# A change to a kernel

A Trainium2 kernel in Tile. Each change is traced through the code before it is run; then its result is given, and at the end why.

## The inputs

From the reference program:

~~~python
D_MODEL = 1024
BATCH = 1
SEQ = 512
DEPTH = 1
HG_HEADS = 4
HG_HD = 128
HG_WIDTH = HG_HEADS * HG_HD
HG_CHUNK = 64
NSA_HEADS = 8
NSA_KV_HEADS = 2
NSA_HD = 64
NSA_GROUP = NSA_HEADS // NSA_KV_HEADS
NSA_WIDTH = NSA_HEADS * NSA_HD
NSA_KV_WIDTH = NSA_KV_HEADS * NSA_HD
N_BRANCH = 3
CMP_BLOCK = 32
CMP_STRIDE = 16
CMP_HIDDEN = 256
SLC_BLOCK = 64
SLC_TOPK = 16
SLC_Q_CHUNK = 64
WIN = 512
WIN_Q_BLOCK = 128
MIX_WIDTH = HG_WIDTH + NSA_WIDTH
ROPE_DIM = NSA_HD // 4
ROPE_THETA = 500000.0
D_FF = 2816
CONV_W = 3
EPS = 1e-6
NEG = -1e30
IN_SIZES = [HG_WIDTH] * 4 + [NSA_WIDTH] + [NSA_KV_WIDTH] * 6 + [N_BRANCH * NSA_HEADS]
IN_COLS = sum(IN_SIZES)
kernel_name = "hymba_hgrn2_nsa_convffn_adaln"
_drawn_inputs = setup_inputs
def setup_inputs(seed: int = 0) -> dict:
    key = jax.random.key(seed)
    ks = jax.random.split(key, 24)
    f32 = jnp.float32
    def nrm(k, shape, s):
        return jax.random.normal(k, shape, f32) * s
    return {
        "x": nrm(ks[0], (BATCH, SEQ, D_MODEL), 1.0),
        "c": nrm(ks[1], (BATCH, D_MODEL), 1.0),
        "positions": (jnp.arange(SEQ, dtype=jnp.int32)[None]
                      + jax.random.randint(ks[2], (BATCH, 1), 0, 4096, dtype=jnp.int32)),
        "w_ada": nrm(ks[3], (DEPTH, D_MODEL, 6 * D_MODEL), D_MODEL ** -0.5),
        "b_ada": nrm(ks[4], (DEPTH, 6 * D_MODEL), 0.02),
        "norm1_g": 1.0 + nrm(ks[5], (DEPTH, D_MODEL), 0.02),
        "w_in": nrm(ks[6], (DEPTH, D_MODEL, IN_COLS), D_MODEL ** -0.5),
        "lb_logits": nrm(ks[7], (DEPTH + 1, HG_WIDTH), 1.0),
        "hg_norm_g": 1.0 + nrm(ks[8], (DEPTH, HG_HD), 0.02),
        "q_norm_g": 1.0 + nrm(ks[9], (DEPTH, NSA_HD), 0.02),
        "k_norm_g": 1.0 + nrm(ks[10], (DEPTH, N_BRANCH, NSA_HD), 0.02),
        "pe_cmp": nrm(ks[11], (DEPTH, 2, CMP_BLOCK, NSA_HD), 0.02),
        "w_cmp1": nrm(ks[12], (DEPTH, 2, CMP_BLOCK * NSA_HD, CMP_HIDDEN), (CMP_BLOCK * NSA_HD) ** -0.5),
        "w_cmp2": nrm(ks[13], (DEPTH, 2, CMP_HIDDEN, NSA_HD), CMP_HIDDEN ** -0.5),
        "w_out": nrm(ks[14], (DEPTH, MIX_WIDTH, D_MODEL), MIX_WIDTH ** -0.5),
        "norm2_g": 1.0 + nrm(ks[15], (DEPTH, D_MODEL), 0.02),
        "w_up": nrm(ks[16], (DEPTH, D_MODEL, 2 * D_FF), D_MODEL ** -0.5),
        "conv_w": nrm(ks[17], (DEPTH, CONV_W, 2 * D_FF), CONV_W ** -0.5),
        "conv_b": nrm(ks[18], (DEPTH, 2 * D_FF), 0.02),
        "w_down": nrm(ks[19], (DEPTH, D_FF, D_MODEL), D_FF ** -0.5),
    }
def setup_inputs(seed=0):
    import zlib
    import numpy as np
    out = dict(_drawn_inputs(seed))
    spreads = {}
    factors = {'norm1_g': 6.484,
     'hg_norm_g': 8.0,
     'q_norm_g': 8.0,
     'k_norm_g': 8.0,
     'pe_cmp': 64.0,
     'norm2_g': 17.031,
     'conv_b': 19.956}
    for name, (base, spread) in spreads.items():
        noise = np.random.default_rng([zlib.crc32(name.encode()), seed]).standard_normal(out[name].shape)
        drawn = base * np.exp(spread * noise) if base else spread * noise
        out[name] = __import__('jax').numpy.asarray(drawn.astype(out[name].dtype))
    for name, factor in factors.items():
        out[name] = (out[name] * factor).astype(out[name].dtype)
    return out
~~~

## The kernel

This version passes the check below. Parts that the changes do not touch are left out, as marked.

~~~python
from contextlib import ExitStack
import numpy as np
import concourse.bass as bass
import concourse.tile as tile
from concourse import mybir
from concourse._compat import with_exitstack
F32 = mybir.dt.float32
F32R = mybir.dt.float32r
BF16 = mybir.dt.bfloat16
I32 = mybir.dt.int32
U8 = mybir.dt.uint8
AF = mybir.ActivationFunctionType
# ... lines 13 to 21 left out
NFF = FF // P
# ... lines 23 to 29 left out
NJ = NFF // 2
NQ = NJ // 2 + 1
ORDERS = [[(q, e) for q in range(NQ - 2) for e in es] + [(q, e) for e in (0, 1) for q in (NQ - 2, NQ - 1)]
# ... lines 33 to 92 left out
def hybrid_layer_kernel(ctx: ExitStack, tc: tile.TileContext, d: dict, out: bass.AP, dbg=None):
    nc = tc.nc
    ve, sc, gp, pe, sp = nc.vector, nc.scalar, nc.gpsimd, nc.tensor, nc.sync
# ... lines 96 to 129 left out
    def dump(name, ap):
        if dbg is not None:
            o = nc.dram_tensor("dbg_" + name, ap.shape, F32, kind="ExternalOutput").ap()
            sp.dma_start(o, f32(ap))
# ... lines 134 to 144 left out
    out_view = out.rearrange("b (i p) c -> p (b i) c", p=P)
# ... lines 146 to 170 left out
    for a in range(2):
        loads += [load(f"d{'ab'[a]}{q}", [min(2, NJ - 2 * q), D],
                       (slice(None), wd_view[:, 4 * q + a:min(4 * q + a + 3, NFF):2])) for q in range(NQ)]
    for q in range(NQ):
        loads += [load(f"d{n}{q}", [min(2, NJ - 2 * q), 512],
                       (slice(None), wd_view[:, 4 * q + a:min(4 * q + a + 3, NFF):2, 512:D])) for a, n in ((0, "x"), (1, "y"))]
    issued = []
    def issue():
        if len(issued) < len(loads):
# ... lines 180 to 184 left out
            for sl, src in pieces:
                sp.dma_start(raw[sl], src)
# ... lines 187 to 212 left out
    def piece(g=False):
        name, _, _ = loads[taken[0] - 1] if ahead_raw else loads[taken[0]]
        if not ahead_raw:
# ... lines 216 to 218 left out
            elif name.startswith("up"):
                ahead_raw.extend(raw[:, s] for s in range(2))
            elif raw.shape[1] == 4 and raw.shape[2] == 256:
# ... lines 222 to 225 left out
        raw = ahead_raw.pop(0)
        ahead.append(form(raw) if name.startswith("up") else parts(raw, None, g))
    ahead_raw = []
    def next_parts(more=True, g=False):
        if not ahead:
            piece(g)
        w = ahead.pop(0)
# ... lines 233 to 236 left out
    sp.dma_start(crow, d["c"].rearrange("b (k p) -> (b k) p", p=P))
# ... lines 238 to 249 left out
    def load_ada():
        k = len(ada)
        r = []
        for half in range(2):
            t = G([4, 2, P], s="ada")
            for e in range(2):
                sp.dma_start(t[:, :, e], ada_first[:, 4 * half:4 * half + 4, e, k * P:(k + 1) * P])
# ... lines 257 to 259 left out
    def load_x():
        xs.append(G([D], s="x"))
        sp.dma_start(xs[-1], x_view[:, len(xs) - 1])
    raw_f = []
    raw_q = []
    def load_q():
# ... lines 266 to 268 left out
        sp.dma_start(issued[k // 4][:, k % 4], win_view[:, k, 2048:2560])
        raw_q.append(issued[k // 4][:, k % 4])
    def load_f():
# ... lines 272 to 275 left out
        sp.dma_start(raw_f[-1], win_view[:, 2 * k:2 * k + 2, 512:768])
# ... lines 277 to 281 left out
    def load_small():
        sp.dma_start(posi, d["positions"].rearrange("b (i p) -> p (b i)", p=P))
        sp.dma_start(gains[:, 0], d["q_norm_g"][0].partition_broadcast(P))
        sp.dma_start(gains[:, 1:4], d["k_norm_g"][0].partition_broadcast(P))
        sp.dma_start(hgg, d["hg_norm_g"].rearrange("b e -> e b"))
# ... lines 287 to 358 left out
    def ada_col(k):
        t, one = arow.pop(k)
# ... lines 361 to 403 left out
        sc.activation(lbv, lbv, AF.Tanh, scale=0.5)
# ... lines 405 to 444 left out
        sc.activation(co, ang, AF.Sin, scale=0.5)
# ... lines 446 to 481 left out
        sc.activation(sq, xs[i], AF.Square, accum_out=ss1[:, i:i + 1])
# ... lines 483 to 524 left out
    def each(f):
        while True:
            f()
            yield
    steps = {"X": each(load_x), "A": each(load_ada), "Q": each(load_q), "F": each(load_f), "M": each(load_small), "I": each(issue),
             "B": each(lambda: sp.dma_start(cb[:, C_LMASK:], d["consts"][:, C_LMASK:])), "G": each(piece),
             "Z": each(lambda: warm_up(1)), "V": vector_rows(), "T": tables}
# ... lines 532 to 544 left out
    for row in FIRST:
        for step in row.split():
            next(steps[step], None)
# ... lines 548 to 585 left out
    def norm(n):
        (src, st, ct, dup, _, _), r = n
# ... lines 588 to 592 left out
        ve.tensor_tensor(rt.rearrange("p t g (f e) -> p t g f e", f=2), swap,
                         st.rearrange("p t (f e) -> p t f e", f=2).unsqueeze(2).to_broadcast([P, t, g, 2, 8]), ALU.mult)
# ... lines 595 to 601 left out
    def prep(steps):
        for step in steps:
            for f, u in [(w[0], w[1:]) for w in step.split()]:
                if f == "s":
                    units[u] = squares(makers[u[0]](int(u[1])))
                elif f == "r":
                    root(units[u])
                elif f == "n":
                    norm(units[u])
                elif f == "f":
                    units[u][0][4](units[u])
                else:
                    units[u][0][5](units.pop(u))
# ... lines 615 to 622 left out
        sc.activation(th, a, AF.Tanh, scale=0.5)
# ... lines 624 to 630 left out
        sc.activation(th, a, AF.Tanh, scale=0.5)
# ... lines 632 to 724 left out
    sp.dma_start(perow, d["pe_cmp"].rearrange("b v (m r) e -> (b v m) (r e)", r=2))
    for r in range(2):
        sp.dma_start(w2[:, :, r], w2_view[:, 0])
    sp.dma_start(w2[:, :, 2], w2_view[:, 1])
# ... lines 729 to 840 left out
    def expo(u, st):
        i, h, bs = u
        if h is None:
            sc.activation(st, st, AF.Exp)
            return st
        pt, mx = st
# ... lines 847 to 855 left out
    def weigh(u, st):
        i, h, bs = u
        if h is None:
            cmp_norm(i, st)
            return st
        if h % 2 == 0:
            first[0] = st[0]
            return st[0]
        pt, su = st
# ... lines 865 to 868 left out
        for a, p_ in enumerate((first[0], pt)):
            for e, b in enumerate(bs):
# ... lines 871 to 900 left out
    def values(i, h, bs, even, odd):
# ... lines 902 to 904 left out
        for e, b in enumerate(bs):
# ... lines 906 to 910 left out
    def attention(beside):
        us = attn_units()
        n = len(us)
        st = {}
        four = []
        for s in range(n + LAG + VLAG):
            if s < n:
                st[s] = scores(us[s])
            yield
            if 0 <= s - LAG < n:
                st[s - LAG] = flip(us[s - LAG], st[s - LAG])
            if s < n:
                st[s] = expo(us[s], st[s])
            if 0 <= s - 1 < n:
                st[s - 1] = weigh(us[s - 1], st[s - 1])
# ... lines 926 to 929 left out
            if us[v][1] is None:
                cmp_values(us[v][0], st.pop(v))
                continue
            four.append((us[v], st.pop(v)))
# ... lines 934 to 939 left out
            elif len(four) == 2:
# ... lines 941 to 1050 left out
    def hg_value_odd():
# ... lines 1052 to 1056 left out
        def flip_out():
            h, v = vts.pop()
# ... lines 1059 to 1098 left out
    def hg_flip(i):
        on = ons.pop(i)
# ... lines 1101 to 1115 left out
    def ada_load():
        if len(aws) < len(ada_rows):
# ... lines 1118 to 1121 left out
            sp.dma_start(raw, ada_view[:, k, s * D:(s + 1) * D])
            aws.append(raw)
    aw_ = [None]
    def ada_sums():
        for n, (s, k) in enumerate(ada_rows):
# ... lines 1127 to 1139 left out
    def ada_row(s):
        acc = aacc.pop(s)
# ... lines 1142 to 1147 left out
        sp.dma_start(adr[s - 3].rearrange("(g c) -> g c", g=4), row[0:P:32])
    def ada_gate(s, res):
        acc = aacc.pop(s)
# ... lines 1151 to 1155 left out
        for c in range(0, D, 512):
            ps = PS()
            for n, t in enumerate(hls.pop(0)):
# ... lines 1159 to 1172 left out
    def cols_load():
        r = TMP([16, P], tag="acol")
        sp.dma_start(r, adr.rearrange("s (k p) -> (s k) p", p=P))
# ... lines 1176 to 1182 left out
    def ada_last(s, res):
        for q in range(2):
# ... lines 1185 to 1188 left out
            sp.dma_start(acc[0:1], d["b_ada"][:, c0:c0 + 512])
            for k in range(KT):
                raw = raws[:, k % 2]
                sp.dma_start(raw, ada_view[:, k, c0:c0 + 512])
# ... lines 1193 to 1228 left out
    sp.dma_start(gt1, d["b_ada"][0, 2 * D:3 * D].partition_broadcast(P))
# ... lines 1230 to 1256 left out
    for row in ORDER:
        for step in row:
            next(streams[step], None)
# ... lines 1260 to 1271 left out
    def out_sum(i, half):
        cols = slice(half * 512, half * 512 + 512)
        tt = TMP([P, T])
        ve.tensor_tensor(tt, ohs.pop((i, half)), gt1[:, cols], ALU.mult)
        ve.tensor_tensor(x1[i][:, cols], x1[i][:, cols], tt, ALU.add)
        sq = TMP([P, T], tag="sq")
        sc.activation(sq, x1[i][:, cols], AF.Square, accum_out=ss2[:, i, half:half + 1])
# ... lines 1279 to 1287 left out
    def h2_flip(i):
        hx = hxs.pop(i)
        for half in range(2):
            hps[half] = PS()
            for k in range(4):
                kk = half * 4 + k
                pe.transpose(hps[half][:, k * P:(k + 1) * P], hx[:, kk * P:(kk + 1) * P], ident)
    h2t = {}
    def h2_scale(half):
        t = h2t[half] = TMP([P, 4, P], tag="h2t")
        for k in range(4):
            kk = half * 4 + k
            pk = hps[half][:, k * P:(k + 1) * P]
            if half:
                ve.tensor_scalar(t[:, k], pk, a2[:, kk:kk + 1], sh2[:, kk:kk + 1], ALU.mult, ALU.add)
            else:
                sc.activation(t[:, k], pk, AF.Identity, bias=sh2[:, kk:kk + 1], scale=a2[:, kk:kk + 1])
    def h2_split(i):
        if not h2T:
            h2T.extend((G([2, T], F32R, s="h2h"), G([2, T], F32R, s="h2l")) for _ in range(KT // 2))
        sl = slice(i * P, (i + 1) * P)
        for q, (hi, lo) in enumerate(h2T):
            split(hi[:, :, sl], lo[:, :, sl], h2t[q // 2][:, q % 2 * 2:q % 2 * 2 + 2])
    cv = cst.tile([P, 176], F32, name="cv")
    crws = []
    def conv_load():
        cw = d["conv_w"].rearrange("b j (k p) -> (b j k) p", p=P)
        for r in range(2):
            crw = TMP([88, P], tag="crow")
            if r == 0:
                sp.dma_start(crw, cw[0:88])
            else:
                sp.dma_start(crw[0:44], cw[88:132])
                sp.dma_start(crw[44:88], d["conv_b"].rearrange("b (k p) -> (b k) p", p=P))
            crws.append(crw)
    def conv_weights():
        for r, crw in enumerate(crws):
            ps = PS()
            pe.transpose(ps[:, 0:88], crw, ident[0:88, 0:88])
            ve.tensor_copy(cv[:, r * 88:(r + 1) * 88], ps[:, 0:88])
    for i in range(NT):
        x1.append(G([D], s="x1"))
        sp.dma_start(x1[i], x_view[:, i])
    next(gate1)
    hg_mix(0)
    next(gate1)
    hg_mix(1)
    out_mm(0, 0, KN)
    cols_sum(acol)
    hg_flip(0)
    hg_mix(2)
    hg_mix(3)
    out_mm(1, 0, KN)
    for _ in gate1:
        pass
    out_weights("oh", 0, 0)
    out_mm(2, 0, KN)
    hg_flip(1)
    hg_flip(2)
    out_mm(3, 0, KN)
    out_mm(0, 0, KH)
    hg_flip(3)
    out_weights("on", 1, 4)
    out_weights("oh", 1, 0)
    out_sum(0, 0)
    out_mm(1, 0, KH)
    out_sum(1, 0)
    conv_load()
    out_mm(2, 0, KH)
    out_sum(2, 0)
    out_mm(3, 0, KH)
    out_sum(3, 0)
    gT = []
    us = {}
    ys = {}
    wts = {}
    def up_mm(st, sl, ks=range(KT)):
        if st not in us:
            us[st] = PS("u")
            if st not in wts:
                wts[st] = next_parts(st < nst - 2)
        hi, lo = wts[st]
# ... lines 1370 to 1376 stand in the diff
        c = s * NFF + f
        y = TMP([P, T], tag="y")
        sc.activation(y, u, AF.Identity, bias=cv[:, 132 + c:133 + c], scale=cv[:, 88 + c:89 + c])
# ... lines 1380 to 1388 stand in the diff
    gQ = {}
    evens = {}
    work = []
    h1, h2 = slice(0, 256), slice(256, 512)
    pk34 = hbm.tile([P, NJ, 2, 2, 256], F32, name="pk34")
    pk22 = hbm.tile([P, NJ, 2, 256], F32, name="pk22")
    def step(n):
        for _ in range(min(n, len(work))):
            fn, *a = work.pop(0)
            fn(*a)
    def g_parts(f, y):
        j, odd = divmod(f, 2)
        tt = ve.tensor_tensor
        if not odd:
            gP[j] = G([2, 2, 256], F32R, s="gP")
            s4 = G([4, 256], s="s4")
            work.extend([(split, gP[j][:, 0, 0], gP[j][:, 0, 1], y[:, h1]),
                         (tt, s4[:, 2], y[:, h1], y[:, h2], ALU.subtract)])
            evens[0] = y, s4
            return
        e, s4 = evens.pop(0)
        s12, s34 = s4[:, 0:2], s4[:, 2:4]
        gQ[j] = G([2, 2, 256], F32R, s="gQ")
        st22 = TMP([P, 2, 256], F32R, tag="st22")
        st34 = G([2, 2, 256], F32R, s="st34")
        work.extend([(tt, s12[:, 0], e[:, h2], y[:, h2], ALU.add),
                     (tt, s12[:, 1], s12[:, 0], e[:, h1], ALU.subtract),
                     (tt, s34[:, 1], y[:, h1], s12[:, 1], ALU.subtract),
                     (split, gQ[j][:, 0, 0], gQ[j][:, 0, 1], y[:, h1]),
                     (split, st22[:, 0], st22[:, 1], y[:, h2]),
# ... lines 1419 to 1424 stand in the diff
        sc.dma_start(pk34[:, j], f32(st34))
    keep = {}
    S34 = {}
    A22 = {}
    rest = []
    srcs = {}
    def sum_a(q):
        raw = take(f"da{q}")
        b11, b12 = raw[:, :, 0:512], raw[:, :, 512:D]
        keep[q] = G([raw.shape[1], 512], s="keep")
        ve.tensor_tensor(keep[q], b12, b11, ALU.subtract)
        srcs[q] = b11, keep[q], None
    def sum_b(q):
        raw = take(f"db{q}")
        b21, b22 = raw[:, :, 0:512], raw[:, :, 512:D]
        ve.tensor_tensor(keep[q], b22, keep[q], ALU.subtract)
        srcs[q] = keep[q], b21, lambda: ve.tensor_tensor(keep[q], b21, keep[q], ALU.subtract)
    def sum_c(q):
        b12, b22 = take(f"dx{q}"), take(f"dy{q}")
        ve.tensor_tensor(b12, b22, b12, ALU.subtract)
        srcs[q] = b12, b22, None
    def forms():
        for n, sum_ in enumerate((sum_a, sum_b, sum_c)):
            for k, (q, e) in enumerate(ORDERS[n > 0]):
                if q not in [z for z, _ in ORDERS[n > 0][:k]]:
                    for z in (q, q + 1) if q == NQ - 2 else (q,):
                        if z < NQ and not (q == NQ - 1):
                            sum_(z)
                    if k == 0:
                        yield None
                w = form(srcs[q][e])
                if q in [z for z, _ in ORDERS[n > 0][:k]] and srcs[q][2]:
                    srcs[q][2]()
                yield w
        for q in range(NQ):
            yield form(keep[q])
    def load_s34(j):
        if j < NJ:
            S34[j] = G([2, 2, 256], F32R, s="S34")
            sp.dma_start(f32(S34[j]), pk34[:, j])
    def load_a22(q):
        n = min(2, NJ - 2 * q)
        A22[q] = G([n, 2, 256], F32R, s="A22")
        sp.dma_start(f32(A22[q]), pk22[:, 2 * q:2 * q + n])
    def load_rest():
        rest.append(G([D], s="rest"))
        sp.dma_start(rest[-1], x1d[:, len(rest) - 1])
    def stat(n, j, a):
        sl = slice(a * P, a * P + P)
        t = {1: lambda: gP[j][:, 0], 5: lambda: gP[j][:, 1], 2: lambda: gQ[j][:, 0], 6: lambda: gQ[j][:, 1],
             7: lambda: S34[j][:, :, 0], 3: lambda: S34[j][:, :, 1], 4: lambda: A22[j // 2][:, j % 2]}[n]()
        return t[:, 0, sl], t[:, 1, sl]
    def product(bank, n, q, w, start=False, rows=False):
        hi, lo = w
        bs = range(min(2, NJ - 2 * q))
        for a, b in [(a, b) for a in range(2) for b in bs] if rows else [(a, b) for b in bs for a in range(2)]:
            mm3(bank[a], *stat(n, 2 * q + b, a), hi[:, b], lo[:, b], start and q + b == 0, False)
    ready = []
    source = forms()
    def sums_first():
        if next(source, None) is not None:
            raise AssertionError
    def look():
        w = next(source, False)
        if w is None:
            w = next(source)
        if w is not False:
            ready.append(w)
    def dn_out(acc, i, half, c0=0, c1=512):
        cols = slice(half * 512 + c0, half * 512 + c1)
        t = TMP([P, T])[:, 0:c1 - c0]
        ve.tensor_tensor(t, acc[:, c0:c1], gt2[:, cols], ALU.mult)
        ve.tensor_tensor(t, t, rest[i][:, cols], ALU.add)
        sp.dma_start(out_view[:, i, cols], t)
    gt2 = wp.tile([P, D], F32, tag="xin", name="gt2", bufs=1)
    ada2 = ada_last(5, gt2)
    lo_half, hi_half, full = slice(0, 256), slice(256, 512), slice(0, 512)
    nst = 2 * NFF
    for i in range(NT):
        out_mm(i, 1, KN + KH)
        if i == 0:
            conv_weights()
        if i:
            h2_flip(i - 1)
            wts[i - 1] = next_parts(False)
        out_sum(i, 1)
        sc.dma_start(x1d[:, i], x1[i])
        out_norm(i)
        if i:
            h2_scale(0)
            h2_scale(1)
        out_scale(i)
        if i:
            h2_split(i - 1)
    up_mm(0, lo_half)
    up_mm(1, lo_half)
    h2_flip(3)
    h2_scale(0)
    h2_scale(1)
    h2_split(3)
    up_mm(2, lo_half)
    up_mm(0, hi_half)
    piece()
    up_mm(1, hi_half)
    up_mm(2, hi_half)
    piece()
    up_post(0)
    for st in range(3, nst):
        up_mm(st, full)
        if st >= nst - 2:
            look()
        up_post(st - 2)
# ... lines 1537 to 1557 stand in the diff
    def end_b():
        for a in range(2):
            ve.tensor_tensor(bV[a], bR[a], w5[a], ALU.add)
# ... lines 1561 to 1601 stand in the diff
        t = TMP([P, T])
        ve.tensor_tensor(t, bR[a], gt2[:, lead], ALU.mult)
        ve.tensor_tensor(rest[2 + a][:, lead], rest[2 + a][:, lead], t, ALU.add)
    for bank, a, cols in ((bS[0], 0, lead), (bS[1], 1, slice(0, 256)), (bV[0], 1, slice(256, 512))):
        for n, (hi, lo, j) in enumerate(ws):
# ... lines 1607 to 1613 stand in the diff
    import concourse.bacc as bacc
    from concourse.bass_utils import run_bass_kernel_spmd
    nc = bacc.Bacc("TRN2", target_bir_lowering=False, num_devices=1, dynamic_dma_scratch_size=SCRATCH)
    arrays, d = {}, {}
    for name in _INS + ["consts"]:
        a = shape_constants() if name == "consts" else np.ascontiguousarray(inputs[name])
        arrays[f"in_{name}"] = a
        d[name] = nc.dram_tensor(f"in_{name}", a.shape, mybir.dt.from_np(a.dtype), kind="ExternalInput").ap()
    out = nc.dram_tensor("out_x", (1, T, D), F32, kind="ExternalOutput").ap()
    with tile.TileContext(nc) as tc:
        hybrid_layer_kernel(tc, d, out)
    r = run_bass_kernel_spmd(nc, [arrays], core_ids=[0])
    return r.results[0]["out_x"]
~~~

## The check

Each version is built for the chip and then run in the instruction-level simulator with its race detector on. The run must end, and the outputs must be finite and agree with the reference within bounds. A version can fail by a data race, a semaphore race, a deadlock, NaN or inf, wrong values, a read of memory that it has not written, or a refusal by the build. The simulator fills memory that was never written with NaN and refuses most reads of bytes that still belong to an earlier tile. Tile gives a tile its slot at its first write; tiles of one tag take their slots in the order in which the code first writes them, while other ready work may be reordered; a deadlock over slots is found when the kernel is built. The race detector takes semaphore waits and drains, with what follows from them, as order. Queue order serves between TensorE's matmuls and transposes, except in the row-tile case below; on another engine it does not order a compute instruction's write after an earlier compute instruction's read, whatever the distance. It also counts as data races, when nothing orders them, two engines on one PSUM bank and 32-partition quadrant, reads included; two matmuls from different row tiles of one tiling mode into one bank and quadrant; and two Pool instructions in which different Q7 cores both read or both write the same 16 partitions, the cores being counted from each operand's start partition. A wait on an engine's compute instruction covers its earlier compute instructions. Most reads of SBUF or PSUM bytes last written under another tensor's name are refused, padding included.

## Change 1, to the kernel above

~~~diff
--- before.py
+++ after.py
@@ -1370,7 +1370,7 @@
         for k in ks:
             mm3(us[st][:, sl], hi[:, k], lo[:, k], h2T[k // 2][0][:, k % 2, sl], h2T[k // 2][1][:, k % 2, sl], k == 0,
                 k == KT - 1)
-    def up_post(st):
+    def up_post(st, silu=True):
         f, s = divmod(st, 2)
         u = us.pop(st)
         step(3)
@@ -1380,9 +1380,9 @@
         ve.scalar_tensor_tensor(y[:, 1:], u[:, :T - 1], cv[:, 44 + c:45 + c], y[:, 1:], ALU.mult, ALU.add)
         ve.scalar_tensor_tensor(y[:, 2:], u[:, :T - 2], cv[:, c:c + 1], y[:, 2:], ALU.mult, ALU.add)
         ys[s] = y
-        if s == 0:
+        if s == 0 and silu:
             sc.activation(y, y, AF.Silu)
-        else:
+        if s:
             ve.tensor_tensor(ys[0], ys[0], y, ALU.mult)
             g_parts(f, ys[0])
     gP = {}
@@ -1419,6 +1419,7 @@
                      (split, gP[j][:, 1, 0], gP[j][:, 1, 1], s12[:, 0]),
                      (split, gQ[j][:, 1, 0], gQ[j][:, 1, 1], s12[:, 1]),
                      (split, st34[:, 0], st34[:, 1], s34),
+                     (lambda: None,),
                      (park, j, st22, st34)])
     def park(j, st22, st34):
         sc.dma_start(pk22[:, j], f32(st22))
@@ -1537,21 +1538,17 @@
         if st % 3:
             next(ada2, None)
     look()
-    up_post(nst - 2)
+    up_post(nst - 2, False)
     bR, bW, bS, bV = ([PS("dn") for _ in range(2)] for _ in range(4))
     def phase(n, xb, x, yb, y, done, each):
-        seen = set()
-        for q, e in ORDERS[n > 0]:
-            w = ready.pop(0)
-            product((xb, yb)[e], (x, y)[e], q, w, n == 0)
-            if q not in seen:
-                seen.add(q)
-                each(q)
+        for k, (q, e) in enumerate(ORDERS[n > 0]):
+            product((xb, yb)[e], (x, y)[e], q, ready.pop(0), n == 0)
             if (q, e) == (NQ - 1, 0):
                 if n < 2:
                     sums_first()
                 done()
             look()
+            each(k)
     def end_a():
         for a in range(2):
             sc.copy(bS[a], bR[a])
@@ -1561,41 +1558,46 @@
     def end_c():
         for a in range(2):
             ve.tensor_tensor(bW[a], bR[a], w5[a], ALU.add)
-    def each_a(q):
-        if q == 0:
+    def each_a(k):
+        if k == 0:
+            sc.activation(ys[0], ys[0], AF.Silu)
+        elif k == 1:
             up_post(nst - 1)
+        elif k % 2:
+            step(3)
         else:
-            step(3)
-            load_s34(q - 1)
-    def each_b(q):
-        load_s34(q + NQ - 1)
+            load_s34(k // 2 - 1)
+    def each_b(k):
+        if k % 2:
+            load_s34(k // 2 + NQ - 1)
     def gate(q):
         ve.tensor_tensor(keep[q], keep[q], gt2[:, 0:512].unsqueeze(1).to_broadcast(list(keep[q].shape)), ALU.mult)
-    def each_c(q):
-        if q in (1, 2):
+    def each_c(k):
+        if k in (0, 1, 2, 3):
             load_rest()
-        if q in (2, 3):
-            gate(q + 2)
-        if q in (3, 4):
-            dn_out(bS[q - 3], q - 3, 0)
-        load_a22(q)
+        if k in (4, 6):
+            gate(k // 2 + 2)
+        if k in (5, 7):
+            dn_out(bS[k // 2 - 2], k // 2 - 2, 0)
+        if k % 2 == 0:
+            load_a22(k // 2)
+        if k > 9:
+            dn_out(bW[k - 10], k - 8, 1)
     phase(0, bR, 1, bW, 5, end_a, each_a)
     w5 = [TMP([P, T], tag="w5") for _ in range(2)]
     for a in range(2):
         sc.copy(w5[a], bW[a])
     phase(1, bR, 6, bS, 2, end_b, each_b)
     phase(2, bR, 7, bV, 3, end_c, each_c)
-    outs = [(bV[0], 0, 1), (bV[1], 1, 1), (bW[0], 2, 1), (bW[1], 3, 1)]
     lead = slice(0, 512)
     ws = []
     for q in range(NQ):
         w = ready.pop(0)
-        if q < 2:
-            load_rest()
         if q < NQ - 2:
             product(bR, 4, q, w, rows=q == NQ - 3)
             look()
-            dn_out(*outs[q])
+            if q < 2:
+                dn_out(bV[q], q, 1)
         else:
             ws += [(hi[:, b], lo[:, b], 2 * q + b) for hi, lo in [w] for b in range(min(2, NJ - 2 * q))]
     for a in range(2):
@@ -1607,7 +1609,7 @@
             mm3(bank[:, cols], *stat(4, j, a), hi[:, cols], lo[:, cols], n == 0, n == len(ws) - 1)
         t = rest[2 + a][:, cols]
         ve.tensor_tensor(t, bank[:, cols], t, ALU.add)
-        sp.dma_start(out_view[:, 2 + a, cols], t)
+        (sc if cols.start == 0 and a else sp).dma_start(out_view[:, 2 + a, cols], t)
 _INS = ["x", "c", "positions", "w_ada", "b_ada", "norm1_g", "w_in", "lb_logits", "hg_norm_g", "q_norm_g",
         "k_norm_g", "pe_cmp", "w_cmp1", "w_cmp2", "w_out", "norm2_g", "w_up", "conv_w", "conv_b", "w_down"]
 def kernel(**inputs):
~~~

### Trace

1. Hunks in order.
   - `up_post` gains `silu=True`; touches `y`, `ys[0]`.
   - `work` gains a no-op tuple before `park`; touches `st22`, `st34`, `pk22`, `pk34` timing.
   - `up_post(nst - 2, False)`; `phase` calls `each(k)` by position, after `look()`.
   - `each_a`, `each_b`, `each_c` are re-indexed: `S34`, `A22`, `rest`, `keep`, `bS`, `bW`.
   - `outs` is removed; the final loop keeps `dn_out(bV[q], q, 1)` for q below 2 and no longer loads `rest`.
   - One final store moves to the ACT queue.

2. Constants. FF is 2816, so NFF = 22, NJ = 11, NQ = 6, nst = 44. Each order has 12 entries. The first eight cover q 0 to 3 with both e, then come (4,0), (5,0), (4,1), (5,1). Hence (5,0) is k = 9. The line that supplies `es` is partly left out; the tail does not depend on it.

3. Is SiLU still applied exactly once for f = 21? `up_post(42, False)` sets `ys[0]` without it. Phase 0 at k = 0 issues `sc.activation(ys[0], ys[0], AF.Silu)`. At k = 1 `up_post(43)` runs `if s:` and multiplies `ys[0]` by `y`. For s = 0 with the default argument the branches act as before, and s = 1 still multiplies. The Silu is traced before the multiply on the same tile, and Tile orders ACT to DVE by that dependency. `evens[0]` holds the y of f = 20, another tile, so no queued item reads `ys[0]` before its Silu.

4. Work queue. An odd f now adds 5 + 3 + 1 + 1 = 10 items and an even one adds 2, which is 12 per four stages, and four `step(3)` calls pop 12. The new tuple unpacks as `fn, *a` with empty `a`, and the lambda takes no arguments. Stage 4j+3 leaves 10; 4j+4 leaves 7; 4j+5 leaves 4 and adds 2; 4j+6 leaves 3; 4j+7 leaves 0 before the next ten. `park` moves from 4j+6 to 4j+7. The next pair's `st22` is first written by its fifth item at 4j+9, so the park is traced ahead of it even if only one slot exists.

5. Last pair, j = 10. Stage 39 adds ten, 40 leaves 7, 41 leaves 6, 42 leaves 3, and stage 43 (k = 1) pops them, including the even split into `gP[10][:, 0]`, before adding ten. `each_a` steps at k = 3, 5, 7, 9, 11, popping 3, 3, 3, 1. Item 6, the split into `gP[10][:, 1]`, runs at k = 5. Product (5,0) at k = 9 reads `gP[10][:, 0]`, written at k = 1. Product (5,1) at k = 11 reads `gP[10][:, 1]`, written at k = 5. `gQ[10]` is complete by k = 7, before phase 1. `park` runs at k = 9 and `load_s34(10)` comes in phase 1. No read comes before its write.

6. `S34` indices. `each_a` loads k//2 − 1 at k = 2, 4, 6, 8, 10: 0 to 4. `each_b` at odd k loads k//2 + 5: 5 to 10. All eleven are issued before phase 2, whose `stat` 7 and 3 read them.

7. Does moving `each` behind `look()` upset the generator? Three looks happen before phase 0 (stages 42, 43 and one after), so three forms are ready. By the end of k = 8, 3 + 9 = 12 forms are out, and at k = 9 `sums_first()` receives the `None` that opens the next list. `look()` still follows `done()`. The count is the same as before the change.

8. `gate`. At k = 4 it takes 4, at k = 6 it takes 5. At phase 2's last look the form index is 24 + 11 + 3 = 38, which is `keep[2]`; `keep[4]` is index 40, formed in the final loop. The forms of `sum_b` that use `keep[4]` and `keep[5]`, and the subtractions into them, are traced in phase 1. Gating lies between both uses.

9. `rest` and output. `load_rest` at k = 0 to 3 gives rest[0..3]. `dn_out(bS[0], 0, 0)` comes at k = 5 and `dn_out(bS[1], 1, 0)` at k = 7. `bS` finished in phase 1. At k = 10 and 11 the calls are `dn_out(bW[0], 2, 1)` and `dn_out(bW[1], 3, 1)`, after `end_c` at k = 9 wrote `bW`. Phase 2 products go only to bR and bV, so `bW` is not disturbed. `bV` gets its last e = 1 product at k = 11 and is read in the final loop at q = 0 and 1. All four half-1 outputs are covered once, as by the old `outs`.

10. Can early `rest` tiles starve the slots? rest[2] and rest[3] now live through most of phase 2. The slot counts behind `G` are left out. Each of these tiles is 4 KiB. By the end of phase 1, 11 `gP` and 11 `gQ` tiles are dead and 11 `S34` have been taken, leaving 11 against 6 `A22` + 4 `rest` = 10, if `G` shares slots. If `rest` had a small private count, the sp queue could stall at rest[2]; the printed lines show no such count. This stays the open risk.

11. PSUM. bR, bW, bS and bV, two banks each, are all live in phase 2 and fill eight banks. u43 is now read after bW is first written: 1 + 2 + 2 = 5 banks. It is released at k = 1, before `end_a` first writes `bS`. `bS` and `bV` are seeded by ACT and DVE and then accumulated onto; the Trainium skill's PSUM page says such writes leave the written bits alone, so earlier matmuls must have set them. u43's own matmuls ran over the full 512 columns, so its bank, whose release moves, carries set bits in every column. The bank assignment rule is not printed.

12. A22. Even k loads 0 to 5, the last at k = 10. The final loop and `ws` read them afterwards.

13. Final store. Only a = 1 with cols 0:256 goes through `sc`; a DMA from ACT to DRAM is legal, and it touches columns disjoint from the sp store at 256:512. In the final loop bV[0] is rewritten from column 256 after its `dn_out` read at q = 0, and Tile orders that pair.

14. Weighing. Every index maps to its former set, and each moved write stays ahead of its read. The riskiest new access is the early rest[2] and rest[3] load, supported by the slot count of step 10 but not by a printed pool size. Next is the late `gP[10][:, 1]` split, closed by `step(3)` at k = 5 against its read at k = 11. The forecast is a pass.

Verdict before the run: it passes the check (chance of passing: 84 in 100).

### Result

The version passed the check. It also gave the right result on a Trainium2 chip.

## Why change 1 passed

A near version produced NaN or inf:

~~~text
NonfiniteError: pk34_3607 has 131072 nan elements, 100%
~~~

From that version to this one:

~~~diff
--- before.py
+++ after.py
@@ -1564,5 +1564,5 @@
         elif k == 1:
             up_post(nst - 1)
-        elif k % 2 and k < 9:
+        elif k % 2:
             step(3)
         else:
@@ -1570,7 +1570,5 @@
     def each_b(k):
         if k % 2:
-            load_s34(k // 2 + NQ - 2)
-        elif k == 10:
-            load_s34(NJ - 1)
+            load_s34(k // 2 + NQ - 1)
     def gate(q):
         ve.tensor_tensor(keep[q], keep[q], gt2[:, 0:512].unsqueeze(1).to_broadcast(list(keep[q].shape)), ALU.mult)
~~~

The easiest place to break is the drain of `work` for the last pair, j = 10. The added `(lambda: None,)` makes ten queued items, with `(park, j, st22, st34)` tenth. Stage 43 pops the three leftovers and then adds these ten. In phase 0, `elif k % 2:` calls `step(3)` at k = 3, 5, 7, 9 and 11, which pops 3, 3, 3, 1 and 0. So `park` runs at k = 9, and `sc.dma_start(pk34[:, j], f32(st34))` is issued before phase 1 loads slab 10.

The near version had `elif k % 2 and k < 9:`. Only k = 3, 5 and 7 stepped, nine items left the queue, and the tenth, `park` for j = 10, never ran. `pk34[:, 10]` then kept the simulator's NaN fill. The message fits in size: one slab is 128 · 2 · 2 · 256 = 131072 elements, 100% NaN. It names `pk34` but no slab; slab 10 follows from the queue, since the `park` for j = 10 is the only one that never runs. The deciding rule is that DRAM never written reads as NaN, from the stated check and the message. The number of items comes from the code.

The trace in hindsight. The forecast was right. Step 5 decided it: after stage 43 the phase steps pop 3, 3, 3, 1, so `park` for j = 10 runs at k = 9. Step 6 puts the load of slab 10 at k = 11 of phase 1, after that write. The counts of steps 4 to 8 recompute as stated. Step 10 rested on the unprinted slot counts of `G`, and step 11 on the unprinted PSUM assignment. The passing build settles the feared slot stall for `rest`, and the correct results in the simulator and on the chip leave no sign of a wrong PSUM seed. Step 14 ranked the `rest` loads as riskiest and did not rank the `park` drain, though step 5 had closed it.

To carry over. When a change adds an item to a deferred work queue or moves its drain calls, count the items left for the last trip and check that the final one, here the DRAM store, is popped before its reader is issued.
